# A change to a kernel

A Trainium2 kernel in raw Bass. Each change is traced through the code before it is run; then its result is given, and at the end why.

## The inputs

From the reference program:

~~~python
D_MODEL = 2048
BATCH = 1
SEQ = 256
DEPTH = 1
DEC_BATCH = 8
DEC_SEQ = 8
PAST_LEN = 2048
PAGE_SIZE = 128
HEAD_DIM = 128
POOL_WINDOWS = (2, 4, 8, 16)
N_POOL_GROUPS = len(POOL_WINDOWS)
POOL_WIDTH = D_MODEL // 4
POOL_GROUP_DIM = POOL_WIDTH // N_POOL_GROUPS
POOL_HIST = max(POOL_WINDOWS) - 1
CONV_WIDTH = 3 * D_MODEL // 8
N_CONV_HEADS = CONV_WIDTH // HEAD_DIM
SHORT_CONV = 3
SGU_WIDTH = 3 * D_MODEL // 8
N_SGU_HEADS = SGU_WIDTH // HEAD_DIM
SGU_HEAD_DIM = HEAD_DIM
CHUNK = 128
MIX_WIDTH = POOL_WIDTH + CONV_WIDTH + SGU_WIDTH
IN_WIDTH = POOL_WIDTH + 3 * CONV_WIDTH + 2 * SGU_WIDTH
D_FF = 11 * D_MODEL // 4
FFN_CONV = 3
EPS = 1e-6
kernel_name = "hybrid_pool_shortconv_chunkgmlp_decoder_step"
_drawn_inputs = setup_inputs
def setup_inputs(seed: int = 0) -> dict:
    key = jax.random.key(seed)
    ks = jax.random.split(key, 24)
    f32 = jnp.float32
    nrm = lambda k, shape, scale: (jax.random.normal(k, shape, f32) * scale)
    gain = lambda k, shape: 1.0 + 0.05 * jax.random.normal(k, shape, f32)
    return {
        "x_prompt": nrm(ks[0], (BATCH, SEQ, D_MODEL), 1.0),
        "x_sample": nrm(ks[1], (DEC_BATCH, DEC_SEQ, D_MODEL), 1.0),
        "state_pool": nrm(ks[2], (DEPTH, DEC_BATCH, POOL_HIST, POOL_WIDTH), 1.0),
        "state_conv": nrm(ks[3], (DEPTH, DEC_BATCH, SHORT_CONV - 1, CONV_WIDTH), 1.0),
        "state_ffn": nrm(ks[4], (DEPTH, DEC_BATCH, FFN_CONV - 1, D_FF), 1.0),
        "g_mix_pre": gain(ks[5], (DEPTH, D_MODEL)),
        "g_mix_post": gain(ks[6], (DEPTH, D_MODEL)),
        "g_ffn_pre": gain(ks[7], (DEPTH, D_MODEL)),
        "g_ffn_post": gain(ks[8], (DEPTH, D_MODEL)),
        "w_in": nrm(ks[9], (DEPTH, D_MODEL, IN_WIDTH), D_MODEL ** -0.5),
        "pool_w": nrm(ks[10], (DEPTH, N_POOL_GROUPS, POOL_GROUP_DIM, POOL_GROUP_DIM), POOL_GROUP_DIM ** -0.5),
        "pool_scale": gain(ks[11], (DEPTH, POOL_WIDTH)),
        "conv_w": nrm(ks[12], (DEPTH, SHORT_CONV, CONV_WIDTH), SHORT_CONV ** -0.5),
        "sgu_norm": gain(ks[13], (DEPTH, SGU_WIDTH)),
        "sgu_w": nrm(ks[14], (DEPTH, N_SGU_HEADS, CHUNK, CHUNK), CHUNK ** -0.5),
        "sgu_b": gain(ks[15], (DEPTH, N_SGU_HEADS, CHUNK)),
        "w_out": nrm(ks[16], (DEPTH, MIX_WIDTH, D_MODEL), MIX_WIDTH ** -0.5),
        "ffn_up": nrm(ks[17], (DEPTH, D_MODEL, 2 * D_FF), D_MODEL ** -0.5),
        "ffn_conv_w": nrm(ks[18], (DEPTH, FFN_CONV, D_FF), FFN_CONV ** -0.5),
        "ffn_conv_b": nrm(ks[19], (DEPTH, D_FF), 0.02),
        "ffn_down": nrm(ks[20], (DEPTH, D_FF, D_MODEL), D_FF ** -0.5),
    }
def setup_inputs(seed=0):
    import zlib
    import numpy as np
    out = dict(_drawn_inputs(seed))
    spreads = {}
    factors = {'pool_scale': 3.035, 'ffn_conv_b': 4.976, 'sgu_b': 2.771}
    for name, (base, spread) in spreads.items():
        noise = np.random.default_rng([zlib.crc32(name.encode()), seed]).standard_normal(out[name].shape)
        drawn = base * np.exp(spread * noise) if base else spread * noise
        out[name] = __import__('jax').numpy.asarray(drawn.astype(out[name].dtype))
    for name, factor in factors.items():
        out[name] = (out[name] * factor).astype(out[name].dtype)
    return out
~~~

## The kernel

This version passes the check below. Parts that the changes do not touch are left out, as marked.

~~~python
from contextlib import ExitStack
import concourse.bass as bass
from concourse import mybir
F32 = mybir.dt.float32
F32R = mybir.dt.float32r
ACT = mybir.ActivationFunctionType
ALU = mybir.AluOpType
P = 128
EPS = 1e-6
WINDOWS = (2, 4, 8, 16)
def hybrid_layer(nc, x_prompt, x_sample, state_pool, state_conv, state_ffn, g_mix_pre, g_mix_post,
                 g_ffn_pre, g_ffn_post, w_in, pool_w, pool_scale, conv_w, sgu_norm, sgu_w, sgu_b,
# ... lines 13 to 16 left out
    NB, TB = x_sample.shape[:2]
    TS = NB * TB
    T = SEQ + TS
    KD = D // P
    NPOOL = len(WINDOWS)
    NCONV = conv_w.shape[2] // P
    NSGU = sgu_norm.shape[1] // P
    NF = ffn_conv_b.shape[1] // P
    PH = state_pool.shape[2]
    CH = state_conv.shape[2]
    GROUPS = 4
    NG = NF // GROUPS
    TT = [(0, P), (P, P), (2 * P, TS)]
    assert SEQ == 2 * P and D == 16 * P and TS == 64 and NG * GROUPS == NF and NF % 2 == 0
# ... lines 31 to 33 left out
    U0 = CG0 + NCONV
# ... lines 35 to 37 left out
    C_V = NSGU
    C_POOL = 2 * NSGU
# ... lines 40 to 44 left out
    WIDE = KD - 4
# ... lines 46 to 54 left out
    CHUNK_B, TILE_B = KD * P * 4, T * 4
# ... lines 56 to 60 left out
    for name, size in (("raw", 4 * CHUNK_B), ("w_hi", 2 * CHUNK_B), ("w_lo", 2 * CHUNK_B),
                       ("xT", KD * TILE_B), ("a_hi", KD * TILE_B), ("a_lo", KD * TILE_B),
                       ("m_hi", KD * TILE_B), ("m_lo", KD * TILE_B), ("f", KD * TILE_B),
                       ("ident", 512), ("ones", 512), ("vec", 4 * 268), ("r_x", TILE_B),
                       ("r_v", TILE_B), ("acc", TILE_B), ("sq", TILE_B), ("cols", 64),
                       ("ffn_hist", 4 * NF * NB * CH), ("ffn_tail_s", 4 * NF * NB * CH),
                       ("ffn_tail_p", 4 * NF * CH), ("ws", 4 * NSGU * P), ("bd", 4 * NSGU * TS),
                       ("pool_w", 4 * NPOOL * P), ("pool_hist", 4 * NPOOL * NB * PH),
                       ("conv_hist", 4 * NCONV * NB * CH), ("pool_tail_p", 4 * NPOOL * PH),
# ... lines 70 to 73 left out
    def sb(name, shape, dt=F32, where=None, plus=0):
        return nc.alloc_sbuf_tensor_at(name, shape, dt, offset=at[where or name] + plus)
# ... lines 76 to 84 left out
    ident = sb("ident", [P, P])
    ones = sb("ones", [P, P])
    vec = sb("vec", [P, 268])
    r_x = sb("r_x", [P, T])
    r_v = sb("r_v", [P, T])
    acc = sb("acc", [P, T])
# ... lines 91 to 97 stand in the diff
    bd = sb("bd", [TS, NSGU, NB, TB])
    pool_w_sb = sb("pool_w", [P, NPOOL, P])
    pool_hist = sb("pool_hist", [P, NPOOL, NB, PH])
    conv_hist = sb("conv_hist", [P, NCONV * NB * CH])
    pool_tail_p = sb("pool_tail_p", [P, NPOOL * PH])
# ... lines 103 to 109 left out
    sgu_raw = sb("sgu_raw", [P, NSGU, P], where="m_lo", plus=11264)
    ffn_raw = sb("ffn_raw", [P, 6, P], where="m_lo", plus=11264 + 3072)
    vec_raw = sb("vec_raw", [P, 3, P], where="f", plus=12 * TILE_B)
    pool_raw = sb("pool_raw", [NB * PH, NPOOL, P], where="f", plus=12 * TILE_B + 1536)
    conv_raw = sb("conv_raw", [NCONV * NB * CH, P], where="f", plus=12 * TILE_B + 3584)
# ... lines 115 to 117 left out
    sgu_bias = sb("sgu_bias", [P, NSGU, P], where="m_lo", plus=4 * TILE_B)
    vs_tok = sb("vs_tok", [TS, NSGU * P], where="m_lo", plus=8192)
# ... lines 120 to 125 left out
    state_out = sb("state_out", [P, 5, P], where="ws")
# ... lines 127 to 143 left out
    ssq = sb("ssq", [P, 4], where="conv_hist")
    rest = sb("rest", [P, 4], where="conv_hist", plus=32)
# ... lines 146 to 165 left out
    with ExitStack() as ctx:
        def sem(name):
            return ctx.enter_context(nc.semaphore(name))
        mm = [ctx.enter_context(nc.psum_tensor(f"mm{i}", [P, 512], F32)) for i in range(2)]
        tb = [ctx.enter_context(nc.psum_tensor(f"tb{i}", [P, 512], F32)) for i in range(6)]
# ... lines 171 to 174 left out
        w_lo_done = sem("w_lo_done")
        used = sem("used")
        drained = [sem(f"drained{i}") for i in range(2)]
        x_in = [sem(f"x_in{i}") for i in range(len(X_PARTS))]
        w_in_part = [sem(f"w_in_part{i}") for i in range(len(X_PARTS))]
        warmed = sem("warmed")
        x_padded = sem("x_padded")
        third_in = [sem(f"third_in{h}") for h in range(2)]
        first_hi = sem("first_hi")
        first_lo = sem("first_lo")
# ... lines 185 to 195 stand in the diff
        corner_done = sem("corner_done")
        bd_done = sem("bd_done")
        pads_done = sem("pads_done")
        x_turned = sem("x_turned")
# ... lines 200 to 202 left out
        summed = sem("summed")
# ... lines 204 to 251 left out
        SUMMED = [1, 2, 1 + KD, 2 + KD, 2 + KD + WIDE]
# ... lines 253 to 259 left out
        Y_ORDER = [(k4, TILES[x]) for x in range(3) for k4 in range(QD)]
# ... lines 261 to 269 left out
        def col(k):
            return vec[:, k:k + 1] if type(k) is int else vec[:, bass.ds(k, 1)]
# ... lines 272 to 276 left out
        V_POOL = V_SGU + NSGU
        V_FCONV = V_POOL + NPOOL
        V_FBIAS = V_FCONV + 3 * NF
        N_VEC0 = V_FCONV
        N_VEC1 = 2 * NF
        def stage_vecs(q):
            rows = 0
            for v in (g_mix_pre, g_mix_post, g_ffn_pre, g_ffn_post, conv_w, sgu_norm, pool_scale):
                n = v.shape[-1] // P * (3 if v is conv_w else 1)
                if v is g_mix_pre:
                    yield None
                    rows += n
# ... lines 289 to 291 left out
                yield q.dma_start(vec_raw[rows:rows + n, 0, :], src)
                rows += n
            fc = ffn_conv_w[0].rearrange("i (j c) -> (i j) c", c=P)
            yield q.dma_start(vec_raw[0:2 * NF, 1, :], fc[0:2 * NF, :])
            yield q.dma_start(vec_raw[0:NF, 2, :], fc[2 * NF:3 * NF, :])
            yield q.dma_start(vec_raw[NF:2 * NF, 2, :], ffn_conv_b[0].rearrange("(j c) -> j c", c=P))
        def stage(q):
            yield q.dma_start(pool_raw[:, :, :], state_pool[0].rearrange("b r (g c) -> (b r) g c", c=P))
            yield q.dma_start(conv_raw[:, :], state_conv[0].rearrange("b r (j c) -> j (b r) c", c=P))
            yield q.dma_start(sgu_raw[:, :, :], sgu_w[0].rearrange("h q s -> q h s"))
            sf = state_ffn[0].rearrange("b r (j c) -> j (b r) c", c=P)
# ... lines 303 to 312 stand in the diff
            q.dma_start(raw[:, 2 * k0 * P:2 * (k0 + nk) * P].rearrange("p (k c) -> p k c", c=2 * P),
                         win_v[:, k0:k0 + nk, U0 * P:(U0 + 2) * P]).then_inc(w_in_part[n], 16)
        block = ctx.enter_context(nc.Block())
        @block.sync
        def _(sp):
            up = ffn_up[0].rearrange("(k p) n -> p k n", p=P)
            wout_v = w_out[0].rearrange("(k p) n -> p k n", p=P)
            down = ffn_down[0].rearrange("(k p) n -> p k n", p=P)
            def wcols(view, b):
                return view[:, :, b * P:(b + 1) * P] if type(b) is int else view[:, :, bass.ds(b * P, P)]
# ... lines 323 to 328 stand in the diff
                sp.dma_start(dst.rearrange("p (k c) -> p k c", c=width), src).then_inc(landed[e], 16)
            xp = x_prompt[0].rearrange("(t p) d -> p t d", p=P)
            def load_x(n):
                k0, nk = X_PARTS[n]
                cs = slice(k0 * P, (k0 + nk) * P)
                sp.dma_start(x_tok[:, 0:2, cs], xp[:, :, cs]).then_inc(x_in[n], 16)
                sp.dma_start(x_tok[0:TS, 2, cs],
                             x_sample.rearrange("b t d -> (b t) d")[:, cs]).then_inc(x_in[n], 16)
            for n in range(len(X_PARTS)):
                load_x(n)
                if n >= BY_ACT:
                    load_w(sp, n)
            for h in range(2):
                ks = slice(h * KD // 2, (h + 1) * KD // 2)
                sp.dma_start(raw[:, 2 * KD * P + h * (KD * P // 2):2 * KD * P + (h + 1) * (KD * P // 2)]
# ... lines 344 to 357 stand in the diff
            for g in range(NPOOL):
                c = C_POOL + g
                load(c // 2, c % 2, wcols(win_v, POOL0 + g))
            with sp.Fori(0, NCONV // 2) as i:
                for n in range(6):
                    load(C_CONV // 2 + 3 * i + n // 2, n % 2,
                         wcols(win_v, (H0, CG0, BG0)[n % 3] + 2 * i + n // 3))
            with sp.Fori(0, KD // 2) as i:
                for e in range(2):
                    load(C_OUT // 2 + i, e, wcols(wout_v, 2 * i + e))
            def store_states():
                sp.wait_ge(states_done, 1)
                sp.dma_start(new_pool_prompt[0, 0].rearrange("r (g c) -> g r c", c=P),
                             state_out[0:NPOOL * PH, 0, :]).then_inc(stored, 16)
                for g in range(NPOOL):
                    sp.dma_start(new_pool_sample[0, :, PH - TB:PH, g * P:(g + 1) * P],
                                 state_out[(g % 2) * TS:(g % 2 + 1) * TS, 1 + g // 2, :]).then_inc(stored, 16)
                sp.dma_start(new_conv_prompt[0, 0].rearrange("r (j c) -> j r c", c=P),
                             state_out[0:NCONV * CH, 3, :]).then_inc(stored, 16)
                sp.dma_start(new_conv_sample[0].rearrange("b r (j c) -> j (b r) c", c=P),
                             state_out[0:NCONV * NB * CH, 4, :]).then_inc(stored, 16)
            n_stored = NPOOL + 3
            for c in range(6):
                sp.wait_ge(w_lo_done, 2 * (C_FFN - 4 + c) + 2)
                sp.wait_ge(w_hi_done, 2 * (C_FFN - 2 + c) + 1)
                off = ((C_FFN + c) % 4) * KD * P
                sp.dma_start(raw[:, off:off + KD * P].rearrange("p (k c) -> p k c", c=P),
                             wcols(up, (c % 2) * NF + c // 2)).then_inc(landed[c % 2], 16)
                if c == 4:
                    store_states()
                    sp.wait_ge(used, C_FFN + 3)
            def load_group(g, n_pairs, i0=0):
                with sp.Fori(i0, NG) as i:
                    q = C_FFN // 2 + g * (PER_GROUP // 2) + i
                    load(q, 0, wcols(up, g * NG + i))
                    load(q, 1, wcols(up, NF + g * NG + i))
                with sp.Fori(0, n_pairs) as i:
                    q = C_FFN // 2 + g * (PER_GROUP // 2) + NG + i
                    for e in range(2):
                        rows = down[:, g * NG:(g + 1) * NG] if type(g) is int else \
                            down[:, bass.ds(g * NG, NG)]
                        load(q, e, rows[:, :, bass.ds((2 * i + e) * P, P)], NG)
            load_group(0, KD // 2, 3)
            with sp.Fori(1, GROUPS - 1) as g:
                load_group(g, KD // 2)
            load_group(GROUPS - 1, WIDE // 2)
            for j, (k0, nk) in enumerate(PIECES):
                k0 += (GROUPS - 1) * NG
                load(q_end + j // 2, j % 2, down[:, k0:k0 + nk, WIDE * P:D], 4 * nk, 512)
            sp.wait_ge(w_lo_done, 4 * q_end)
            sp.dma_start(gain[:, :], g_ffn_post[:, WIDE * P:D].to_broadcast([P, 512])).then_inc(gain_b_in, 16)
            sp.wait_ge(taken, 1 + max(n for n, u in enumerate(UNITS) if u[1] == "state"))
            sp.dma_start(new_ffn_prompt[0, 0].rearrange("r (j c) -> j r c", c=P),
                         ffn_out[0:NF * CH, 0, :]).then_inc(stored, 16)
            nf = new_ffn_sample[0].rearrange("b r (j c) -> j (b r) c", c=P)
            for n in range(6):
                m = min(8, NF - 8 * n)
                sp.dma_start(nf[8 * n:8 * n + m], ffn_out[0:16 * m, 1 + n, :]).then_inc(stored, 16)
            n_stored += 7
            for n, (k4, i) in enumerate(Y_ORDER):
                t0, nt = TT[i]
                cs = slice(k4 * 512, (k4 + 1) * 512 - (n == len(Y_ORDER) - 1) * 256)
                sp.wait_ge(y_done, n + 1)
                dst = y_prompt[0, t0:t0 + P, cs] if i < 2 else \
                    y_sample.rearrange("b t d -> (b t) d")[:, cs]
                sp.dma_start(dst, y_tok[0:nt, i, cs]).then_inc(stored, 16)
                n_stored += 1
            sp.wait_ge(stored, 16 * (n_stored + 1))
        @block.tensor
        def _(pe):
# ... lines 428 to 439 left out
            def chunk(q, e, hi, lo, order, ready_hi=None, ready_lo=None, beside=None, bank=None,
                      hurry=False, w=None):
                pe.wait_ge(w_lo_done, 4 * q + 2 * e + 2 - hurry)
                if bank is None and (type(q) is not int or q >= 1):
                    pe.wait_ge(drained[e], q)
                out = (bank or mm[e])[:, 0:T]
                for n, k in enumerate(order):
                    if hurry and n == KD // 2:
                        pe.wait_ge(w_lo_done, 4 * q + 2 * e + 2)
                    for small in (beside or {}).get(n, ()):
                        small()
                    last = passes(out, e, k, hi, lo, n == 0, n == len(order) - 1,
                                  ready_hi and ready_hi(n), ready_lo and ready_lo(n), w)
                last.then_inc(used, 1)
# ... lines 454 to 456 left out
            def token_sums(n):
                pe.wait_ge(summed, SUMMED[n])
# ... lines 459 to 464 left out
                for i, (t0, nt) in enumerate(tiles):
                    last = pe.matmul(bank[0:nt, i:i + 1], acc[:, t0:t0 + nt], ones[:, 0:1],
                                     start=True, stop=True)
                last.then_inc(total, 1)
            def out_sums(part):
                if part is acc:
                    pe.wait_ge(summed, SUMMED[2])
# ... lines 472 to 474 left out
                for i, t0 in enumerate((0, P, T - P)):
                    last = pe.matmul(tb[5][:, i:i + 1], part[:, t0:t0 + P], ones[:, 0:1],
                                     start=(part is acc and i == 0), stop=(part is sq and i == 2))
                if part is sq:
                    last.then_inc(total, 1)
# ... lines 480 to 496 left out
            def turn_x(k):
# ... lines 498 to 504 left out
                for t0, nt in TT:
                    last = pe.transpose(tb[k % 6][:, t0:t0 + P], x_tok[:, t0 // P, k * P:(k + 1) * P],
                                        ident[:, :])
                last.then_inc(x_turned, 1)
            order = range(KD)
            pe.wait_ge(gain_in, 16)
            pe.transpose(mm[1][:, 0:KD], vec_raw[0:KD, 0, :], ident[0:KD, 0:KD]).then_inc(vecs_t, 1)
# ... lines 512 to 517 left out
            for k in range(KD):
                n = X_PART[k]
                if k == X_PARTS[n][0]:
                    pe.wait_ge(*((w_lo_done, n - N_FIRST + 1) if n >= N_FIRST else (first_lo, n + 1)))
                for e in range(2):
                    last = passes(mm[e][:, 0:T], e, k, a_hi, a_lo, k == 0, k == KD - 1,
# ... lines 524 to 527 left out
                    elif e == 0 and k + AHEAD < KD:
                        turn_x(k + AHEAD)
                if k in (KD // 2 - 1, KD - 1):
                    last.then_inc(used, 1)
            def small_inputs():
                pe.wait_ge(vecs_in, 16 * N_VECS)
                pe.wait_ge(vecs_done, 1)
                for e in range(2):
                    pe.wait_ge(x_copied[e], KD // 2)
# ... lines 537 to 556 stand in the diff
                pe.matmul(tb[0][0:TS, 0:NSGU * TB], sel[:, :], ws[0:TB, :, 0:TB],
                          start=True, stop=True).then_inc(corner_mm, 1)
            pe.wait_ge(*copied(10))
            chunk(1, 0, a_hi, a_lo, order, bank=tb[4], hurry=True)
            chunk(1, 1, a_hi, a_lo, order, hurry=True)
            small_inputs()
            with pe.Fori(2, NSGU // 2) as q:
# ... lines 564 to 576 left out
            def turn_v(j):
                if j >= 2:
                    pe.wait_ge(v_tok_done, j - 1)
                for i, (t0, n) in enumerate(TT):
                    last = pe.transpose(tb[j % 2][0:n, i * P:(i + 1) * P],
                                        f[:, (NSGU + j) * T + t0:(NSGU + j) * T + t0 + n], ident[:, :])
                last.then_inc(v_turned, 1)
            def gate_v(j):
# ... lines 585 to 588 left out
                for i in range(2):
                    pe.matmul(out[:, i * P:(i + 1) * P], v_tok[:, j % 2, i * P:(i + 1) * P],
                              ws[:, j, :], start=True, stop=True)
# ... lines 592 to 594 left out
            def mixers(g):
                j = 2 * g
                return {1: [lambda: turn_v(j)], 2: [lambda: turn_v(j + 1)], 5: [lambda: pool_map(g)],
                        8: [lambda: gate_v(j)], 10: [lambda: gate_v(j + 1)]}
            chunk(C_POOL // 2, 0, a_hi, a_lo, order, beside={12: [lambda: token_sums(1)]})
# ... lines 600 to 605 stand in the diff
            chunk(C_CONV // 2, 1, a_hi, a_lo, order, beside={5: [lambda: pool_map(3)]})
            with pe.Fori(C_CONV // 2 + 1, C_OUT // 2) as q:
                pair(q, a_hi, a_lo, order)
            chunk(C_OUT // 2, 0, m_hi, m_lo, READY, lambda n: (m_hi_done, n + 1),
                  lambda n: (m_lo_done, n + 1))
            def turn_states():
                pe.wait_ge(zz_free, NPOOL)
                pe.wait_ge(zc_free, NCONV + 1)
                pe.transpose(tb[3][0:NPOOL * PH, 0:P], pool_tail_p[:, :], ident[:, :])
                for i in range(2):
                    pe.transpose(tb[3][:, (i + 1) * P:(i + 2) * P], pool_tail_s[:, i * P:(i + 1) * P], ident[:, :])
                pe.transpose(tb[3][0:NCONV * CH, 3 * P:4 * P], conv_tail_p[:, :], ident[:, :])
                pe.transpose(tb[4][0:NCONV * NB * CH, 0:P], conv_tail_s[:, :], ident[:, :]).then_inc(states_t, 1)
# ... lines 619 to 623 left out
            pe.wait_ge(w_lo_done, 2 * C_FFN + 2)
            pe.wait_ge(drained[0], C_FFN // 2)
# ... lines 626 to 641 left out
            for k in range(KD):
                hi, lo = tile(a_hi, k), tile(a_lo, k)
                parts = []
                for j in range(3):
                    if k in (0, KD // 2):
                        pe.wait_ge(w_lo_done, 4 * q0 + 2 * j + 1 + k // (KD // 2))
# ... lines 648 to 654 left out
                for j, (whi, wlo) in enumerate(parts):
                    last = pe.matmul(tb[j][:, 0:T], whi, lo, start=False, stop=(k == KD - 1))
                    if k == KD - 1:
                        last.then_inc(used, 1)
                if k == KD // 2 - 1:
                    last.then_inc(third_half, 1)
# ... lines 661 to 664 left out
            pe.wait_ge(drained[1], q0)
            chunk(q0 + 2, 1, a_hi, a_lo, order, bank=mm[1], hurry=True)
            pe.wait_ge(drained[0], q0)
# ... lines 668 to 675 left out
            def turn_unit(n):
# ... lines 677 to 682 left out
                if what == "state":
                    pe.wait_ge(zf_free, NF + 1)
                    if k4 == 0:
                        pe.transpose(bank[0:NF * CH, 0:P], ffn_tail_p[:, :], ident[:, :])
                    for j in range(3) if k4 == 0 else range(3, 6):
                        r, o = (P if j < 5 else 64), (j + 1 if k4 == 0 else j - 3) * P
                        last = pe.transpose(bank[0:r, o:o + P], ffn_tail_s[:, j * P:j * P + r], ident[:, :])
                else:
                    pe.wait_ge(f_gained, 4 * k4 + 4)
                    t0, nt = TT[i]
                    for k in range(4):
                        o = (4 * k4 + k) * T + t0
                        last = pe.transpose(bank[0:nt, k * P:(k + 1) * P], f[:, o:o + nt], ident[:, :])
                last.then_inc(turned, 1)
# ... lines 697 to 709 left out
            def rows(i, j):
# ... lines 711 to 714 left out
                for k in range(k0, k0 + nk):
# ... lines 716 to 719 left out
                    if i < 2:
                        pe.matmul(out[:, :], hi, whi, start=False, stop=False)
                        pe.matmul(out[:, :], hi, wlo, start=False, stop=False)
                        last = pe.matmul(out[:, :], m_lo[:, k * T + t0:k * T + t0 + nt], whi,
                                         start=False, stop=end)
                    else:
# ... lines 726 to 731 left out
                        last = pe.matmul(out[:, :], both, whi, start=False, stop=end)
# ... lines 733 to 740 left out
            pe.wait_ge(drained[0], q_end)
            for j in range(len(PIECES)):
                pe.wait_ge(w_lo_done, 4 * q_end + 2 * j + 2)
                last = rows(2, j)
                if j == 2:
                    last.then_inc(rows_done, 1)
                if j == 1:
                    add_samples()
                last = rows(0, j)
                if j == 2:
                    last.then_inc(rows_done, 1)
# ... lines 752 to 755 left out
                if j == 1:
                    pe.wait_ge(drained[1], q_end)
                    token_sums(4)
            for j in range(len(PIECES)):
                last = rows(1, j)
            last.then_inc(rows_done, 1)
        @block.scalar
        def _(act):
# ... lines 764 to 804 left out
            for k in range(KD):
                act.wait_ge(x_turned, k + 1)
# ... lines 807 to 812 left out
            def keep_u(c, j, e, bank=None):
                act.wait_ge(used, c + 1)
                act.activation(tile(uT, j), (bank or mm[e])[:, 0:T], ACT.Copy).then_inc(drained[e], 1)
# ... lines 816 to 855 left out
            def sgu_hi(j):
                act.wait_ge(mix_ready, j + 1)
                act.activation(tile(m_hi, M_SGU + j), tile(vT, NSGU + j), ACT.Copy).then_inc(m_hi_done, 1)
# ... lines 859 to 871 left out
            with act.Fori(0, NCONV // 2) as i:
                for n in range(6):
                    if n % 3 == 2:
                        act.wait_ge(mix_ready, NSGU + 2 * i + n // 3 + 1)
# ... lines 876 to 878 left out
            def take_out(c, m, e):
                act.wait_ge(used, c + 1)
                act.wait_ge(summed, SUMMED[1] + m)
                act.activation(sq[:, :], mm[e][:, 0:T], ACT.Square).then_inc(squared, 1)
                act.activation(tile(f, m), mm[e][:, 0:T], ACT.Copy,
                               scale=col(V_MIX_POST + m)).then_inc(drained[e], 1)
# ... lines 885 to 904 left out
            act.wait_ge(w_lo_done, 2 * (C_FFN + 1) + 2)
            split_half(C_FFN + 2, 1, third_w[1][0], -HALF)
            act.wait_ge(used, C_FFN)
            act.wait_ge(summed, SUMMED[2])
            act.activation(sq[:, :], mm[1][:, 0:T], ACT.Square).then_inc(squared, 1)
            root(2)
            act.activation(tile(f, KD - 1), mm[1][:, 0:T], ACT.Copy,
                           scale=col(V_MIX_POST + KD - 1)).then_inc(drained[1], 1)
# ... lines 913 to 958 left out
            def group(g, last):
# ... lines 960 to 996 left out
                for m in range(WIDE):
# ... lines 998 to 1005 left out
                    act.wait_ge(drained[m % 2], qd + m // 2 + 1)
                    act.wait_ge(summed, SUMMED[3] + m)
# ... lines 1008 to 1016 left out
            def square_rows(x):
                i = TILES[x]
                nt = TT[i][1]
                if i == 2:
                    act.wait_ge(s_full, 1)
                    rows = f_tok[11][0:TS, :]
                else:
                    act.wait_ge(rows_done, x + 1)
                    rows = tb[4 + i][:, :]
# ... lines 1026 to 1053 left out
        def _(dve):
            def split_half(c, h, hi, lo, base=0):
                off = (c % 4) * KD * P + h * (KD * P // 2)
                d = slice(base + h * (KD * P // 2), base + (h + 1) * (KD * P // 2))
                dve.wait_ge(w_hi_done, 2 * c + h + 1)
                dve.tensor_tensor(lo[:, d], raw[:, off:off + KD * P // 2], hi[:, d].bitcast(F32),
                                  ALU.subtract).then_inc(w_lo_done, 1)
            def split_lo(q, e, blocks=KD):
                off = (q % 2) * (2 * KD * P) + e * KD * P
                half = blocks * P // 2
                for h in range(2):
                    dve.wait_ge(w_hi_done, 4 * q + 2 * e + h + 1)
                    o = off + h * half
                    src = raw[:, o:o + half] if type(q) is int else raw[:, bass.ds(o, half)]
                    d = slice(e * KD * P + h * half, e * KD * P + (h + 1) * half)
                    dve.tensor_tensor(w_lo[:, d], src, w_hi[:, d].bitcast(F32),
                                      ALU.subtract).then_inc(w_lo_done, 1)
# ... lines 1071 to 1075 left out
            def stats(n, width):
# ... lines 1077 to 1084 left out
                for i in range(3):
                    dve.tensor_scalar(diag[:, i, :], ident[:, :], r[:, i:i + 1], None, ALU.mult).then_inc(diag_done, 1)
# ... lines 1087 to 1089 left out
            dve.tensor_copy(sel[:, :].rearrange("s (b t) -> s b t", b=NB),
                            ident[0:TB, 0:TB].rearrange("s (a t) -> s a t", a=1).to_broadcast([TB, NB, TB])
                            ).then_inc(sel_done, 1)
            dve.wait_ge(vecs_t, 1)
            dve.tensor_copy(vec[:, 0:KD], mm[1][:, 0:KD]).then_inc(vecs_done, 1)
            dve.wait_ge(vecs_done, 1)
            def split_part(n, hi_done, done):
                k0, nk = X_PARTS[n]
                dve.wait_ge(hi_done, n - N_FIRST + 1 if n >= N_FIRST else n + 1)
                o = slice(2 * k0 * P, 2 * (k0 + nk) * P)
                dve.tensor_tensor(w_lo[:, o], raw[:, o], w_hi[:, o].bitcast(F32), ALU.subtract).then_inc(done, 1)
            def w_part(n):
                split_part(n, w_hi_done if n >= N_FIRST else first_hi, w_lo_done if n >= N_FIRST else first_lo)
# ... lines 1103 to 1111 left out
                    w_part(W_AFTER.index(k))
                if k % 2 and k < LATE:
                    keep_x(k)
            split_lo(1, 0)
# ... lines 1116 to 1146 stand in the diff
                    dve.wait_ge(used, 2 * q + e + 1)
                    dve.tensor_tensor(tile(vT, 2 * q + e), mm[e][:, 0:T], r_x[:, :],
                                      ALU.mult).then_inc(drained[e], 1)
                    split_lo(q + 1, e)
            def fill_zz(g, c, e):
# ... lines 1152 to 1154 left out
                dve.tensor_copy(samples(zz, LP, WP, 0, PH), pool_hist[:, g, :, :])
                dve.tensor_tensor(zz[:, PH:LP], mp[e], r_x[:, 0:SEQ], ALU.mult)
                dve.tensor_tensor(samples(zz, LP, WP, PH, WP), ms[e],
                                  r_x[:, SEQ:T].rearrange("p (b t) -> p b t", b=NB),
                                  ALU.mult).then_inc(drained[e], 1)
                dve.wait_ge(drained[e], c // 2 + 1)
# ... lines 1161 to 1185 left out
            def gate(j):
                dve.wait_ge(sgu_mm, j + 1)
                out = tb[2 + j % 2]
                v0 = (NSGU + j) * T
# ... lines 1190 to 1197 left out
                dve.tensor_tensor(tile(f, NSGU + j), tile(f, NSGU + j), tile(uT, j),
                                  ALU.mult).then_inc(mix_ready, 1)
            def gate_lo(j):
                dve.wait_ge(m_hi_done, READY.index(M_SGU + j) + 1)
                dve.tensor_tensor(tile(m_lo, M_SGU + j), tile(f, NSGU + j),
# ... lines 1203 to 1208 stand in the diff
            split_lo(q0 + 1, 0)
            dve.wait_ge(r_done, 2)
            for j in range(NSGU):
                dve.scalar_tensor_tensor(out=tile(vT, NSGU + j), in0=tile(vT, NSGU + j),
                                         scalar=col(V_SGU + j), in1=r_v[:, :], op0=ALU.mult,
                                         op1=ALU.mult).then_inc(v_normed, 1)
            pool_windows(0)
            for g in range(1, NPOOL):
                fill_zz(g, C_POOL + g, g % 2)
                split_lo(q0 + 1 + g // 2, g % 2)
# ... lines 1219 to 1223 left out
            split_lo(q0 + 3, 0)
# ... lines 1225 to 1228 left out
            with dve.Fori(0, NCONV // 2) as i:
                q = C_CONV // 2 + 3 * i
                for h2 in range(2):
# ... lines 1232 to 1240 left out
                    dve.tensor_tensor(hs[:, :], mm[e][:, 0:T], r_x[:, :], ALU.mult).then_inc(drained[e], 1)
                    dve.wait_ge(drained[e], q + n // 2 + 1)
                    head_step(dve.tensor_tensor(hs[:, :], hs[:, :], r_x[:, :], ALU.mult))
                    split_lo(q + (n + 3) // 2, 1 - e)
# ... lines 1245 to 1248 left out
                    dve.tensor_copy(samples(zc, LC, WC, 0, CH),
                                    conv_hist[:, bass.ds(j * (NB * CH), NB * CH)]
                                    .rearrange("p (b r) -> p b r", b=NB))
                    dve.tensor_tensor(zc[:, CH:LC], mp[e], hs[:, 0:SEQ], ALU.mult)
                    dve.tensor_tensor(samples(zc, LC, WC, CH, WC), ms[e],
                                      hs[:, SEQ:T].rearrange("p (b t) -> p b t", b=NB),
                                      ALU.mult).then_inc(drained[e], 1)
                    dve.wait_ge(drained[e], q + n // 2 + 1)
# ... lines 1257 to 1261 left out
                    split_lo(q + (n + 3) // 2, 1 - e)
# ... lines 1263 to 1265 left out
                    dve.tensor_tensor(hs[:, :], mm[e][:, 0:T], r_x[:, :], ALU.mult).then_inc(drained[e], 1)
                    dve.wait_ge(drained[e], q + n // 2 + 1)
# ... lines 1268 to 1270 left out
                    dve.wait_ge(m_hi_done, NPOOL + NSGU + j + 1)
# ... lines 1272 to 1275 left out
                    dve.wait_ge(m_lo_done, NPOOL + NSGU + j + 1)
# ... lines 1277 to 1280 left out
            def add_out_square(m):
                dve.wait_ge(squared, m + 1)
                dve.wait_ge(summed, SUMMED[1] + m)
                dve.tensor_tensor(acc[:, :], acc[:, :], sq[:, :], ALU.add).then_inc(summed, 1)
# ... lines 1285 to 1305 left out
            dve.wait_ge(drained[0], C_FFN // 2)
            dve.wait_ge(drained[1], C_FFN // 2)
# ... lines 1308 to 1338 left out
            dve.tensor_tensor(acc[:, :], tile(f, 0), tile(f, 1), ALU.add).then_inc(summed, 1)
# ... lines 1340 to 1345 left out
            def up_step(g, i, n, early=False, blocks=KD):
# ... lines 1347 to 1354 left out
                dve.tensor_tensor(samples(zf, LC, WC, CH, WC),
                                  gate_mm[:, SEQ:T].rearrange("p (b t) -> p b t", b=NB),
                                  r_v[:, SEQ:T].rearrange("p (b t) -> p b t", b=NB),
                                  ALU.mult).then_inc(drained[0], 1)
                dve.wait_ge(drained[0], q + 1)
# ... lines 1360 to 1373 left out
                dve.tensor_tensor(val[:, :], val_mm[:, 0:T], r_v[:, :], ALU.mult).then_inc(drained[1], 1)
                dve.wait_ge(drained[1], q + 1)
# ... lines 1376 to 1386 left out
            def add_down(q, e, m):
                dve.wait_ge(used, 2 * q + e + 1)
                dve.tensor_tensor(tile(f, m), mm[e][:, 0:T], tile(f, m), ALU.add).then_inc(drained[e], 1)
# ... lines 1390 to 1393 left out
            def group(g, last):
# ... lines 1395 to 1405 left out
                def add_square(m):
                    dve.wait_ge(squared, 2 * KD + m + 1)
                    dve.wait_ge(summed, SUMMED[3] + m)
                    dve.tensor_tensor(acc[:, :], acc[:, :], sq[:, :], ALU.add).then_inc(summed, 1)
                def split_wide(j):
# ... lines 1411 to 1414 left out
                    for h in range(2):
                        dve.wait_ge(w_hi_done, 4 * q_end + 2 * j + h + 1)
                        d = slice(base + h * half, base + (h + 1) * half)
                        dve.tensor_tensor(dst[:, d], raw[:, off + h * half:off + (h + 1) * half],
                                          his[:, d].bitcast(F32), ALU.subtract).then_inc(w_lo_done, 1)
# ... lines 1420 to 1477 left out
            def leave(*pieces, cs=slice(0, 512)):
                for k4, i in pieces:
                    nt = TT[i][1]
                    piece = y_tok[0:nt, i, k4 * 512 + cs.start:k4 * 512 + cs.stop]
                    dve.scalar_tensor_tensor(out=piece, in0=f_tok[3 * k4 + i][0:nt, cs],
# ... lines 1483 to 1499 left out
            for h in range(2):
                leave(Y_ORDER[-1], cs=slice(h * 256, (h + 1) * 256))
        @block.gpsimd
        def _(pool):
# ... lines 1504 to 1509 left out
            step(pool.memset(ident[:, :], 0.0))
            pool.memset(ones[:, :], 1.0)
            pool.affine_select(out=ident[:, :], in_=ident[:, :], compare_op=ALU.not_equal, fill=1.0,
# ... lines 1513 to 1517 left out
            def add_square(src, first, last):
                dst = acc if first else sq
                ins = pool.tensor_tensor(dst[:, :], src, src, ALU.mult)
                step(ins)
                if not first:
                    ins = pool.tensor_tensor(acc[:, :], acc[:, :], sq[:, :], ALU.add)
                    if last:
                        ins.then_inc(summed, 1)
                    else:
                        step(ins)
# ... lines 1528 to 1534 stand in the diff
            pool.wait_ge(x_turned, KD)
            pool.memset(zz[:, 0:PH], 0.0).then_inc(pads_done, 1)
            pool.wait_ge(corner_done, 1)
            step(pool.affine_select(out=bd[:, :, :, :], in_=bd[:, :, :, :], compare_op=ALU.is_ge, fill=0.0,
                                    base=0, pattern=[[0, NSGU], [-TB, NB], [0, TB]], channel_multiplier=1))
            pool.affine_select(out=bd[:, :, :, :], in_=bd[:, :, :, :], compare_op=ALU.is_ge, fill=0.0,
                               base=TB - 1, pattern=[[0, NSGU], [TB, NB], [0, TB]],
                               channel_multiplier=-1).then_inc(bd_done, 1)
            pool.wait_ge(r_done, 1)
            pool.wait_ge(drained[1], NSGU // 2)
            for j in range(NSGU):
                pool.tensor_tensor(tile(uT, j), tile(uT, j), r_x[:, :], ALU.mult).then_inc(u_scaled, 1)
            pool.wait_ge(spread, 1)
            for j in range(NSGU):
                c = C_V + j
                pool.wait_ge(drained[c % 2], c // 2 + 1)
                add_square(tile(vT, NSGU + j), j == 0, j == NSGU - 1)
            for g in range(NPOOL):
                c = C_POOL + g
                pool.wait_ge(drained[c % 2], c // 2 + 1)
# ... lines 1555 to 1557 left out
            pool.wait_ge(v_tok_done, NSGU)
            pool.dma_start(new_chunk_v[0].rearrange("b t c -> (b t) c"), vs_tok[:, :]).then_inc(v_stored, 16)
            with pool.Fori(0, NCONV // 2) as i:
                for h2 in range(2):
                    c = 3 * h2 + 1
                    j = 2 * i + h2
                    pool.wait_ge(drained[c % 2], C_CONV // 2 + 3 * i + c // 2 + 1)
# ... lines 1565 to 1571 left out
            pool.wait_ge(summed, SUMMED[3])
            pool.memset(f[:, :], 0.0).then_inc(f_zeroed, 1)
            def save_zf(g, i, n):
                pool.wait_ge(drained[0], C_FFN // 2 + g * (PER_GROUP // 2) + i + 1)
# ... lines 1576 to 1610 left out
~~~

## The check

Each version is built for the chip and then run in the instruction-level simulator with its race detector on. The run must end, and the outputs must be finite and agree with the reference within bounds. A version can fail by a data race, a semaphore race, a deadlock, NaN or inf, wrong values, a read of memory that it has not written, or a refusal by the build. The simulator fills memory that was never written with NaN and refuses most reads of bytes that still belong to an earlier tile.

## Change 1, to the kernel above

~~~diff
--- before.py
+++ after.py
@@ -91,7 +91,7 @@
     sq = sb("sq", [P, T])
     cols = sb("cols", [P, 4, 4])
     diag = sb("diag", [P, 3, P], where="acc")
-    ffn_hist = sb("ffn_hist", [P, NF * NB * CH])
+    ffn_hist = sb("ffn_hist", [P, 6 * P])
     ffn_tail_s = sb("ffn_tail_s", [P, NF * NB * CH])
     ffn_tail_p = sb("ffn_tail_p", [P, NF * CH])
     ws = sb("ws", [P, NSGU, P])
@@ -185,11 +185,13 @@
         gain_in = sem("gain_in")
         vecs_in = sem("vecs_in")
         staged = sem("staged")
+        late_in = sem("late_in")
         consts = sem("consts")
         vecs_t = sem("vecs_t")
         vecs_done = sem("vecs_done")
         hists_t = sem("hists_t")
         hists_done = sem("hists_done")
+        ws_blocks = sem("ws_blocks")
         tril_done = sem("tril_done")
         corner_mm = sem("corner_mm")
         sel_done = sem("sel_done")
@@ -303,10 +305,11 @@
             for n in range(6):
                 m = min(8, NF - 8 * n)
                 yield q.dma_start(ffn_raw[0:16 * m, n, :], sf[8 * n:8 * n + m])
+        def stage_late(q):
             yield q.dma_start(pool_w_sb[:, :, :], pool_w[0].rearrange("g c d -> c g d"))
             yield q.dma_start(sgu_bias[:, :, :],
                               sgu_b.rearrange("a h q -> a (h q)").to_broadcast([P, NSGU * P]))
-        N_VECS, N_STAGED = 6 + 3, 3 + 6 + 2
+        N_VECS, N_STAGED, N_LATE = 6 + 3, 3 + 6, 2
         win_v = w_in[0].rearrange("(k p) n -> p k n", p=P)
         def load_w(q, n):
             k0, nk = X_PARTS[n]
@@ -323,6 +326,8 @@
             def load(q, e, src, blocks=KD, width=P, first=False):
                 if not first:
                     sp.wait_ge(w_hi_done, 4 * q + 2 * e - 3)
+                elif q == 2:
+                    sp.wait_ge(w_lo_done, 1 if e == 0 else 4)
                 off = (q % 2) * (2 * KD * P) + e * KD * P
                 dst = raw[:, off:off + blocks * P] if type(q) is int else \
                     raw[:, bass.ds(off, blocks * P)]
@@ -344,14 +349,16 @@
                              .rearrange("p (k c) -> p k c", c=P),
                              win_v[:, ks, (U0 + 2) * P:(U0 + 3) * P]).then_inc(third_in[h], 16)
             load(1, 1, wcols(win_v, U0 + 3), first=True)
-            load(2, 0, wcols(win_v, U0 + 4))
+            load(2, 0, wcols(win_v, U0 + 4), first=True)
             vecs = stage_vecs(sp)
             next(vecs)
             for d in vecs:
                 d.then_inc(vecs_in, 16)
             for d in stage(sp):
                 d.then_inc(staged, 16)
-            load(2, 1, wcols(win_v, U0 + 5))
+            load(2, 1, wcols(win_v, U0 + 5), first=True)
+            for d in stage_late(sp):
+                d.then_inc(late_in, 16)
             with sp.Fori(3, NSGU) as q:
                 for e in range(2):
                     load(q, e, wcols(win_v, U0 + 2 * q + e))
@@ -537,20 +544,11 @@
                 for j, (n, o) in enumerate(((N_VEC0, 0), (N_VEC1, N_VEC0), (N_VEC1, N_VEC0 + N_VEC1))):
                     pe.transpose(tb[0][:, o:o + n], vec_raw[0:n, j, :], ident[0:n, 0:n])
                 pe.wait_ge(staged, 16 * N_STAGED)
-                pe.wait_ge(drained[0], 2)
                 n = NB * PH
                 for g in range(NPOOL):
                     pe.transpose(tb[1][:, g * n:(g + 1) * n], pool_raw[:, g, :], ident[0:n, 0:n])
                 n = NCONV * NB * CH
-                pe.transpose(tb[2][:, 0:n], conv_raw[:, :], ident[0:n, 0:n])
-                for j in range(NSGU):
-                    pe.transpose(tb[3 + j // 4][:, (j % 4) * P:(j % 4 + 1) * P], sgu_raw[:, j, :], ident[:, :])
-                for j in range(6):
-                    n = P if j < 5 else 64
-                    o = tb[5][:, j * P:j * P + n] if j < 4 else \
-                        tb[4][:, 256 + (j - 4) * P:256 + (j - 4) * P + n]
-                    last = pe.transpose(o, ffn_raw[0:n, j, :], ident[0:n, 0:n])
-                last.then_inc(hists_t, 1)
+                pe.transpose(tb[2][:, 0:n], conv_raw[:, :], ident[0:n, 0:n]).then_inc(hists_t, 1)
             def corners():
                 pe.wait_ge(tril_done, 1)
                 pe.wait_ge(sel_done, 1)
@@ -600,6 +598,7 @@
             chunk(C_POOL // 2, 1, a_hi, a_lo, order, beside={2: [lambda: spread_r(1)]})
             pe.wait_ge(v_normed, NSGU)
             pe.wait_ge(bd_done, 1)
+            pe.wait_ge(late_in, 16 * N_LATE)
             chunk(C_POOL // 2 + 1, 0, a_hi, a_lo, order, beside=mixers(0))
             chunk(C_POOL // 2 + 1, 1, a_hi, a_lo, order, beside=mixers(1))
             chunk(C_CONV // 2, 0, a_hi, a_lo, order, beside=mixers(2))
@@ -1116,31 +1115,37 @@
             for k in range(LATE + 1, KD, 2):
                 keep_x(k)
             split_lo(1, 1)
+            dve.wait_ge(staged, 16 * N_STAGED)
+            for b in range(4):
+                for a in range(4):
+                    rows, cs = slice(32 * b, 32 * b + 32), slice(32 * a, 32 * a + 32)
+                    dve.transpose(ws[cs, :, rows], sgu_raw[rows, :, cs]).then_inc(ws_blocks, 1)
             split_lo(2, 0)
             def fold_x(n):
                 return dve.tensor_tensor(tile(x_sq, 0, n), tile(x_sq, 0, n), tile(x_sq, n, n), ALU.add)
             dve.wait_ge(x_squared, 4)
             step(fold_x(KD // 2))
+            dve.wait_ge(hists_t, 1)
+            dve.tensor_copy(vec[:, KD:268], tb[0][:, KD:268])
+            dve.tensor_copy(pool_hist[:, :, :, :].rearrange("p g b r -> p (g b r)"), tb[1][:, 0:480])
+            dve.tensor_copy(conv_hist[:, :], tb[2][:, 0:96]).then_inc(hists_done, 1)
+            split_lo(2, 1)
             step(fold_x(KD // 4))
             step(fold_x(KD // 8))
             dve.tensor_tensor(acc[:, :], tile(x_sq, 0), tile(x_sq, 1), ALU.add).then_inc(summed, 1)
-            dve.wait_ge(hists_t, 1)
-            dve.tensor_copy(vec[:, KD:268], tb[0][:, KD:268])
-            dve.tensor_copy(pool_hist[:, :, :, :].rearrange("p g b r -> p (g b r)"), tb[1][:, 0:480])
-            dve.tensor_copy(conv_hist[:, :], tb[2][:, 0:96])
-            dve.tensor_copy(ws[:, 0:4, :].rearrange("p j q -> p (j q)"), tb[3][:, :])
-            dve.tensor_copy(ws[:, 4:6, :].rearrange("p j q -> p (j q)"), tb[4][:, 0:256])
-            dve.tensor_copy(ffn_hist[:, 0:512], tb[5][:, :])
-            dve.tensor_copy(ffn_hist[:, 512:704], tb[4][:, 256:448]).then_inc(hists_done, 1)
-            split_lo(2, 1)
-            for q in range(3, NSGU // 2 + 1):
-                for e in range(2):
-                    split_lo(q, e)
+            split_lo(3, 0)
+            split_lo(3, 1)
             stats(0, D)
             dve.wait_ge(corner_mm, 1)
             dve.tensor_copy(bd[:, :, :, :],
                             tb[0][0:TS, 0:NSGU * TB].rearrange("s (j a q) -> s j a q", j=NSGU, a=1)
                             .to_broadcast([TS, NSGU, NB, TB])).then_inc(corner_done, 1)
+            for b in range(4):
+                n = 6 if b < 2 else 5
+                for a in range(4):
+                    rows, cs = slice(32 * b, 32 * b + 32), slice(32 * a, 32 * a + 32)
+                    dve.transpose(ffn_hist[cs, :].rearrange("p (n r) -> p n r", r=P)[:, 0:n, rows],
+                                  ffn_raw[rows, 0:n, cs])
             dve.wait_ge(r_done, 1)
             with dve.Fori(C_V // 2, C_POOL // 2) as q:
                 for e in range(2):
@@ -1203,6 +1208,7 @@
                                   tile(m_hi, M_SGU + j).bitcast(F32), ALU.subtract).then_inc(m_lo_done, 1)
             q0 = C_POOL // 2
             stats(1, NSGU * P)
+            dve.wait_ge(late_in, 16 * N_LATE)
             dve.wait_ge(pads_done, 1)
             dve.wait_ge(hists_done, 1)
             fill_zz(0, C_POOL, 0)
@@ -1528,7 +1534,7 @@
             pool.wait_ge(w_lo_done, 6)
             pool.dma_start(new_pool_sample[0, :, 0:PH - TB, :],
                            state_pool[0, :, TB:PH, :]).then_inc(hist_stored, 16)
-            pool.wait_ge(hists_done, 1)
+            pool.wait_ge(ws_blocks, 16)
             pool.affine_select(out=ws[:, :, :], in_=ws[:, :, :], compare_op=ALU.is_ge, fill=0.0,
                                base=0, pattern=[[0, NSGU], [1, P]],
                                channel_multiplier=-1).then_inc(tril_done, 1)
~~~

### Trace

1. The hunks, in order.
- `ffn_hist` grows from `[P, NF*NB*CH]` (704 columns) to `[P, 6*P]` (768).
- New semaphores `late_in` and `ws_blocks`.
- `stage` loses the `pool_w_sb` and `sgu_bias` DMAs to `stage_late`; N_STAGED goes from 11 to 9, and N_LATE is 2.
- `load`: with `first` set and q == 2, the wait becomes `w_lo_done` 1 (e = 0) or 4 (e = 1).
- SP: `load(2, 0)` and `load(2, 1)` take `first=True`; the late DMAs follow.
- PE `small_inputs`: the `drained[0]` wait and the transposes of `sgu_raw` and `ffn_raw` go; `hists_t` moves to the conv transpose.
- PE waits for `late_in` before `chunk(C_POOL // 2 + 1, 0, ...)`.
- DVE: 16 block transposes into `ws`, 16 into `ffn_hist`; histories copied before `split_lo(2, 1)`.
- DVE waits for `late_in` before `fill_zz(0, ...)`.
- Pool waits for `ws_blocks` 16 instead of `hists_done`.

2. Does the larger `ffn_hist` overwrite a neighbour? The size list reserves 4·44·8·2 = 2816 bytes; the tensor now spans 3072. The last 256 bytes, columns 704 to 767, lie in what follows it. For b = 0 and 1 the transposes take n = 6, with rows up to 63, so the sixth block ends at column 640 + 63 = 703. For b = 2 and 3, `n = 5` ends at 639. Columns 704 to 767 are never written by these lines. On the source side, the sixth DMA has m = min(8, 44 − 40) = 4, so 64 rows, exactly what b < 2 reads. This closes by the line `n = 6 if b < 2 else 5`.

3. Are the transposes legal and right? Each takes 32 partitions, starting at 0, 32, 64 or 96, and 32-column blocks. The Trainium skill (VectorE page) gives the DVE transpose as independent 32×32 blocks from SBUF to SBUF. The loops put block (b, a) at (a, b), so the full 128×128 transpose is assembled. Each instruction has one SBUF input, so the hang rule about two inputs in different quadrants does not apply. `dve.wait_ge(staged, 16 * N_STAGED)` covers all 3 + 6 = 9 DMAs, `sgu_raw` and `ffn_raw` among them.

4. Counts on the split staging. `stage` yields pool, conv, sgu and six ffn pieces: 9. `stage_late` yields 2. Both DVE and PE wait for 32 on `late_in`, its full total. `sgu_bias` and `pool_w_sb` are needed by the gates and pool maps, whose PE calls come after the wait. The part of those helpers that is left out is not judged.

5. Can the corner matmul overwrite `tb[0]` while `vec` is copied from it? Formerly `tril_done` followed `hists_done`; now it follows `ws_blocks`, which DVE raises before `dve.tensor_copy(vec[:, KD:268], tb[0][:, KD:268])`. The matmul into `tb[0][0:TS, 0:NSGU * TB]` waits on `tril_done` and `sel_done`. `split_lo(2, 1)` follows the copies on DVE, and `chunk(2, 1, ...)` needs `w_lo_done` 4·2 + 2 + 2 = 12, or 11 with hurry. Either count lies past the copies. If `corners` is called after that chunk, the order holds; the call is in left-out lines, so this stays undecided.

6. The removed `drained[0]` wait in `small_inputs`: `chunk(1, 0, ..., bank=tb[4])` leaves results in `tb[4]`, which the removed transposes also wrote. The remaining ones write `tb[0]`, `tb[1]` and `tb[2]`, already guarded by `x_copied`. No removed ordering is needed there.

7. The new waits in `load`, as buffer protection. For q = 2, off = 0 + e·2048, so e = 0 replaces raw columns 0 to 2047 and e = 1 columns 2048 to 4095. Those held pair 0, loaded as `raw[:, 2*k0*P : 2*(k0+nk)*P]`. Four `w_lo_done` increments belong to q = 0, since chunk (1, 0) needs 6 in full. At 4, DVE has subtracted every part, each after the matching hi, so e = 1 is safe as a buffer. At 1, safety needs the parts up to N_FIRST to cover k < 8; `X_PARTS` is left out, so this is undecided.

8. The same waits, as protection of `landed[e]`. Each load does `.then_inc(landed[e], 16)`. The old wait is `w_hi_done` 4q + 2e − 3. Chunk (q − 1, e) has its first hi half counted at 4(q − 1) + 2e + 1 = 4q + 2e − 3. The number is therefore exactly the proof that the previous DMA on `landed[e]` had landed and been consumed. The FFN loop has the same split: `w_lo_done` for the slot, and separately `w_hi_done, 2 * (C_FFN - 2 + c) + 1` for the chunk two earlier on the same `landed[c % 2]`.

9. Apply this to e = 0. Chunk (1, 0) comes in on `third_in`, and pair 0 on `w_in_part`, so `load(2, 0)` is the first user of `landed[0]`. Dropping the wait loses nothing there.

10. Apply it to e = 1. `load(1, 1, ..., first=True)` is the first increment of 16 on `landed[1]`. `load(2, 1)` is the second. It formerly waited for `w_hi_done` 4·2 + 2 − 3 = 7, after chunk (1, 1) had been read. It now waits for `w_lo_done` 4, which only shows that pair 0 is split. DVE runs `split_lo(1, 0)` and `split_lo(1, 1)` after those parts, so a value of 4 says nothing about chunk (1, 1) having landed.

11. Does anything else on SP order them? Between the two loads SP issues the vector and staging DMAs, with no wait on `landed[1]` or on `w_hi_done`. Queue order does not help: the Trainium skill (DMA page) says completion is not FIFO per issuing engine, and that two DMAs in flight on one semaphore let a wait for the first pass on increments of the second.

12. What is the consumer's threshold? The wait on `landed[1]` is in left-out lines. In the passing version, though, `load(2, 1)` was not issued until `w_hi_done` 7, the first half of chunk (1, 1). A wait above 16 for that chunk would have hung there, and the change does not touch it. So the hi pass of chunk (1, 1) waits for at most 16, and now increments of either DMA can meet it.

13. Weighing. The unordered reuse of `landed[1]` follows from printed lines and holds by dependency, even if in time the earlier transfer usually lands first. Steps 5 and 7 leave only possible races, dependent on unseen lines. The transposes and the split staging look sound. The forecast is a semaphore race on `landed[1]`, between `load(1, 1)` and `load(2, 1)`.

Verdict before the run: it fails with a semaphore race (chance of passing: 17 in 100).

### Result

The version failed with a semaphore race.

~~~text
SemaphoreRace: Activation (I-4049) waits for semaphore $101 landed1 >= 16, which can be met by SP (I-162) (incremented it to 16) and also by SP (I-184) (incremented it to 32): on hardware the wait may pass after either.
~~~

## Trying a fix

Steps 10 to 12 found this. Activation I-4049 is likely the hi pass of chunk (1, 1); SP I-162 is `load(1, 1)` and SP I-184 is `load(2, 1)`, which raise `landed1` to 16 and 32. Only `load(2, 1)` needs its old wait, `w_hi_done` 7.

~~~diff
--- before.py
+++ after.py
@@ -328,5 +328,5 @@
                     sp.wait_ge(w_hi_done, 4 * q + 2 * e - 3)
                 elif q == 2:
-                    sp.wait_ge(w_lo_done, 1 if e == 0 else 4)
+                    sp.wait_ge(w_lo_done, 1)
                 off = (q % 2) * (2 * KD * P) + e * KD * P
                 dst = raw[:, off:off + blocks * P] if type(q) is int else \
@@ -357,5 +357,5 @@
             for d in stage(sp):
                 d.then_inc(staged, 16)
-            load(2, 1, wcols(win_v, U0 + 5), first=True)
+            load(2, 1, wcols(win_v, U0 + 5))
             for d in stage_late(sp):
                 d.then_inc(late_in, 16)
~~~

`w_hi_done` 7 comes after the hi pass has taken chunk (1, 1), so the second increment of `landed[1]` follows the wait for 16. The staging DMAs precede this wait, so DVE's wait on `staged` cannot close a cycle. The early `load(2, 0)` keeps `w_lo_done` 1 and remains the first user of `landed[0]`. The remaining risk is a race over raw or staging bytes that rests on left-out lines. Chance of passing: 76 in 100.

The patched version failed with a data race.

~~~text
RaceCondition: Single-core race (core 0)
WRITE(zz_88) without proper synchronization with prior op WRITE(x_sq_98) which is Activation instruction #44, but this WRITE is only synchronized with Activation instructions through #42.
Prior Instruction I-4055 : ACT Activation out=[dt.float32@x_sq_98_set+1280:[[5120, 128], [1, 1280]]] in=[dt.float32@xT_52_set+1280:[[5120, 128], [1, 1280]], 0, 1, 0] func=ActivationFunctionType.Square  update:S[x_squared]++1
Current Instruction I-7325 :  PL Memset wait:S[x_turned]>=16 out=[dt.float32@zz_88_set:[[455, 128], [1, 15]]] mode=Const constant=0  update:S[pads_done]++1
~~~

### A second try, on top of the first

The first fault is gone; one that it hid now shows. Pool I-7325 is `pool.memset(zz[:, 0:PH], 0.0)`; the prior write, I-4055, is Activation #44, a Square into `x_sq`, which shares bytes with `zz`. Pool is ordered only through Activation #42. `x_turned` 16 counts PE transposes. Formerly Pool first waited for `hists_done`, raised after DVE's wait for `x_squared` 4 and its folds. Change 1 replaced that with `ws_blocks` 16, raised before both. The repair must restore that order: `corner_done` comes after the folds on DVE, and Pool's next line waits for it, so the two lines swap. `tril_done` lost the same order: `corners` writes `tb[0]`, which DVE copies into `vec`, and its call is in left-out lines, so as a precaution PE waits for `hists_done` there.

~~~diff
--- before.py
+++ after.py
@@ -551,4 +551,5 @@
                 pe.transpose(tb[2][:, 0:n], conv_raw[:, :], ident[0:n, 0:n]).then_inc(hists_t, 1)
             def corners():
+                pe.wait_ge(hists_done, 1)
                 pe.wait_ge(tril_done, 1)
                 pe.wait_ge(sel_done, 1)
@@ -1540,6 +1541,6 @@
                                channel_multiplier=-1).then_inc(tril_done, 1)
             pool.wait_ge(x_turned, KD)
+            pool.wait_ge(corner_done, 1)
             pool.memset(zz[:, 0:PH], 0.0).then_inc(pads_done, 1)
-            pool.wait_ge(corner_done, 1)
             step(pool.affine_select(out=bd[:, :, :, :], in_=bd[:, :, :, :], compare_op=ALU.is_ge, fill=0.0,
                                     base=0, pattern=[[0, NSGU], [-TB, NB], [0, TB]], channel_multiplier=1))
~~~

After `corner_done`, every Square and every fold of `x_sq` precedes the memset. DVE raises `corner_done` before it waits for `pads_done`, so the swap closes no cycle. PE's wait for `hists_done` repeats an order that `tril_done` carried before the change, and `hists_t` comes from the earlier `small_inputs`. No count or space changes. Another access in left-out lines may also have leaned on the old Pool wait; that is the main risk. Chance of passing: 72 in 100.

The patched version passed the check.

The pass confirms that both reported races are gone. The patch cures them, though it was not run on a chip. `load(2, 1)` gives up its early issue, and the memset now also waits for `stats(0, D)` and the write of `bd`, more than the folds require. PE's `hists_done` wait guesses at where `corners` is called and was not tested alone. "has taken chunk (1, 1)" is false: 7 counts its first half.

## Why change 1 failed

Two DMAs may not be in flight together on one semaphore when a wait for the first can be met by the second. The DMA page of the Trainium skill gives the chip's side: engines finish independently, and stale reads were measured on trn2. A run on a chip could therefore read stale data, if the second transfer's early completions come first.

The second fault has its own rule: swapping a semaphore for an earlier one drops each order that only the old one carried.

The trace in hindsight. The forecast was right. Steps 8 and 10 to 12 decided it, by reading `4 * q + 2 * e - 3` as the proof that the previous DMA on `landed[e]` had landed and been waited for.

Step 10 is false in "after chunk (1, 1) had been read": `w_hi_done` 7 counts only the first of its two halves, as step 12 says; 8 would be both. The word "consumed" in step 8 holds for the semaphore wait only, for the same reason.

Step 12 inferred the threshold of 16 for a left-out wait from the order of the passing version, and the first message confirms it. Step 7 left the wait of 1 for `load(2, 0)` undecided; the patched version keeps it, and the check accepts it. Step 5 is not settled by the run, because the patched version adds a wait at that place. Steps 2, 3 and 4 are borne out by the pass.

Step 5 followed the swap of `hists_done` for `ws_blocks` only to `tb[0]`. The trace missed that the same swap also freed Pool's memset of `zz` from the Squares and folds of `x_sq`. That `zz` and `x_sq` share bytes is not in the printed lines; the second message showed it, so that fault could be suspected from the lost order, but not proved.

To carry over. When a DMA is issued earlier by replacing its wait, check separately what the old wait proved for the buffer and for the completion semaphore. If a wait counts only an earlier DMA on that semaphore, and the new DMA's increment is ordered neither after that wait nor after the increments that it counts, a free buffer is not enough. When any wait is swapped for an earlier one, also check each later instruction of that engine, and of the engines that wait for it, for an order it took from the old wait.
